# A change to a kernel

A Trainium2 kernel in Tile. Each change is traced through the code before it is run; then its result is given, and at the end why.

## The inputs

From the reference program:

~~~python
D_MODEL = 2048
BATCH = 1
SEQ = 256
DEPTH = 1
D_MLSTM = D_MODEL // 2
N_MLSTM_HEADS = 4
DV_HEAD = D_MLSTM // N_MLSTM_HEADS
DQK_HEAD = DV_HEAD // 2
D_QK = N_MLSTM_HEADS * DQK_HEAD
MLSTM_CHUNK = 128
CONV_WIDTH = 4
D_GMLP = D_MODEL - D_MLSTM
N_GMLP_GROUPS = 8
GMLP_GROUP = D_GMLP // N_GMLP_GROUPS
SPATIAL_CHUNK = 128
D_FF = 5632
N_SUBLAYERS = 3
N_MOD = 3
EPS = 1e-6
D_IN = 2 * D_QK + 2 * D_MLSTM + 2 * N_MLSTM_HEADS + 2 * D_GMLP
SPLITS = tuple(np.cumsum([D_QK, D_QK, D_MLSTM, D_MLSTM, N_MLSTM_HEADS, N_MLSTM_HEADS, D_GMLP])[:].tolist())
kernel_name = "hymba_style_mlstm_gmlp_macaron_adaln"
_first_inputs = setup_inputs
_narrow_inputs = setup_inputs
~~~

The reference program's inputs, by name, type and shape:

~~~text
x: float32 [1, 256, 2048]
c: float32 [1, 2048]
w_ada: float32 [1, 2048, 18432]
b_ada: float32 [1, 18432]
g_pre: float32 [1, 3, 2048]
g_post: float32 [1, 3, 2048]
w_ff_gate: float32 [1, 2, 2048, 5632]
w_ff_up: float32 [1, 2, 2048, 5632]
w_ff_down: float32 [1, 2, 5632, 2048]
w_in: float32 [1, 2048, 5128]
conv_w: float32 [1, 4, 1024]
conv_b: float32 [1, 1024]
b_igate: float32 [1, 4]
b_fgate: float32 [1, 4]
g_mhnorm: float32 [1, 4, 256]
gmlp_ln_g: float32 [1, 1024]
gmlp_ln_b: float32 [1, 1024]
w_spatial: float32 [1, 8, 128, 128]
b_spatial: float32 [1, 8, 128]
w_out: float32 [1, 2048, 2048]
~~~

## The kernel

This version passes the check below.

~~~python
from contextlib import ExitStack
import concourse.bass as bass
import concourse.tile as tile
from concourse import mybir
from concourse.masks import make_identity
from concourse._compat import with_exitstack
F32 = mybir.dt.float32
F32R = mybir.dt.float32r
AF = mybir.ActivationFunctionType
ALU = mybir.AluOpType
AX = mybir.AxisListType
P = 128
D = 2048
S = 256
NT = S // P
NK = D // P
FF = 5632
FB = 512
NBLK = FF // FB
EPS = 1e-6
H = 4
DV = 256
DM = 1024
BIG = 1.0e30
Q0, K0, V0, O0, G0, U0, GV0 = 0, 512, 1024, 2048, 3072, 3080, 4104
@with_exitstack
def tile_layer(
    ctx: ExitStack,
    tc: tile.TileContext,
    x, c, w_ada, b_ada, g_pre, g_post, w_ff_gate, w_ff_up, w_ff_down, w_in,
    conv_w, conv_b, b_igate, b_fgate, g_mhnorm, gmlp_ln_g, gmlp_ln_b,
    w_spatial, b_spatial, w_out, out,
):
    nc = tc.nc
    x, out, c = x[0], out[0], c[0]
    w_ada, b_ada, g_pre, g_post = w_ada[0], b_ada[0], g_pre[0], g_post[0]
    w_ff_gate, w_ff_up, w_ff_down = w_ff_gate[0], w_ff_up[0], w_ff_down[0]
    w_in, w_out, conv_w, conv_b = w_in[0], w_out[0], conv_w[0], conv_b[0]
    b_igate, b_fgate, g_mhnorm = b_igate[0], b_fgate[0], g_mhnorm[0]
    gmlp_ln_g, gmlp_ln_b = gmlp_ln_g[0], gmlp_ln_b[0]
    w_spatial, b_spatial = w_spatial[0], b_spatial[0]
    hpool = ctx.enter_context(tc.tile_pool(name="hpool", bufs=1))
    NW = 4
    wsp = ctx.enter_context(tc.tile_pool(name="wsp", bufs=NW))
    big = ctx.enter_context(tc.tile_pool(name="big", bufs=1))
    rawp = ctx.enter_context(tc.tile_pool(name="rawp", bufs=8))
    tp = ctx.enter_context(tc.tile_pool(name="tp", bufs=6))
    adap = ctx.enter_context(tc.tile_pool(name="adap", bufs=2))
    bigv = ctx.enter_context(tc.tile_pool(name="bigv", bufs=1))
    cpool = ctx.enter_context(tc.tile_pool(name="cpool", bufs=1))
    sm = ctx.enter_context(tc.tile_pool(name="sm", bufs=2))
    psp = ctx.enter_context(tc.tile_pool(name="psp", bufs=8, space=bass.MemoryType.PSUM))
    uid = [0]
    def nm(s):
        uid[0] += 1
        return f"{s}_{uid[0]}"
    def ps():
        return psp.tile([P, 512], F32, tag="ps", name=nm("ps"))
    def t2(shape=(P, 512), dtype=F32):
        return tp.tile(list(shape), dtype, tag="t2", name=nm("t2"))
    def small(shape, tag):
        return sm.tile(list(shape), F32, tag=tag, name=nm(tag))
    free_slots = list(range(9))
    VSLOT = 4
    class Half:
        def __init__(self, t):
            self.t = xt[:, t, :]
        def free(self):
            pass
    class Slot:
        def __init__(self, shape, dtype=F32):
            self.i = free_slots.pop(0)
            pool = bigv if self.i == VSLOT else big
            self.t = pool.tile(list(shape), dtype, tag=f"s{self.i}", name=nm("big"))
        def free(self):
            free_slots.append(self.i)
    ident = cpool.tile([P, P], F32, name="ident")
    make_identity(nc, ident)
    ones = cpool.tile([P, P], F32, name="ones")
    nc.gpsimd.memset(ones, 1.0)
    onesr = cpool.tile([P, P], F32R, name="onesr")
    nc.scalar.copy(onesr, ones)
    nhalf = cpool.tile([P, 8], F32, name="nhalf")
    nc.gpsimd.memset(nhalf, -0.5)
    xt = cpool.tile([P, NT, D], F32, name="xt")
    v2r, v1r = t2((64, P)), t2((P, P))
    nc.sync.dma_start(xt[:, 0, :], x[0:P, :])
    nc.sync.dma_start(v2r[0:16], c.rearrange("(k p) -> k p", p=P))
    nc.sync.dma_start(xt[:, 1, :], x[P:2 * P, :])
    nc.sync.dma_start(v2r[16:64], g_pre.rearrange("j (k p) -> (j k) p", p=P))
    nc.sync.dma_start(v1r, b_ada[0:P * P].rearrange("(k p) -> k p", p=P))
    v1 = cpool.tile([P, P], F32, name="v1")
    v2 = cpool.tile([P, 64], F32, name="v2")
    v3 = cpool.tile([P, 48], F32, name="v3")
    cs = cpool.tile([P, NK], F32, name="cs")
    pt = ps()
    nc.tensor.transpose(pt[:, 0:64], v2r, ident[0:64, 0:64])
    nc.scalar.activation(cs, pt[:, 0:16], AF.Silu)
    nc.vector.tensor_copy(v2, pt[:, 0:64])
    pt = ps()
    nc.tensor.transpose(pt[:, 0:P], v1r, ident)
    nc.vector.tensor_copy(v1, pt[:, 0:P])
    hh = hpool.tile([P, NK, S], F32R, name="hh")
    hl = hpool.tile([P, NK, S], F32R, name="hl")
    am = cpool.tile([P, 3, NK], F32, name="am")
    bm = cpool.tile([P, 3, NK], F32, name="bm")
    gg = [None]
    last_split = [None]
    floor = [None, None]
    last_update = [None]
    def behind(ins, other):
        if other is not None:
            tc.add_manual_dep(ins.ins, other.ins.name, mybir.DependencyInfo(
                mybir.DependencyClass.NoSync, mybir.DependencyReason.DATA), reason="order")
    def ada_sums(runs, n):
        acc = adap.tile([P, 2, 512], F32, tag="acc", name=nm("acc"))
        nk = 512 // n
        for k0 in range(0, NK, nk):
            raw = rawp.tile([P, nk, 2, n], F32, tag="raw", name=nm("raw"))
            if runs[1] == runs[0] + n:
                nc.sync.dma_start(
                    raw.rearrange("p k r n -> p k (r n)"),
                    w_ada[k0 * P:(k0 + nk) * P, runs[0]:runs[0] + 2 * n].rearrange("(k p) n -> p k n", p=P))
            else:
                for r in range(2):
                    nc.sync.dma_start(
                        raw[:, :, r, :], w_ada[k0 * P:(k0 + nk) * P, runs[r]:runs[r] + n].rearrange(
                            "(k p) n -> p k n", p=P))
            yield acc
            for j in range(nk):
                k = k0 + j
                a = acc[:, :, 0:n]
                if k == 0:
                    ins = nc.vector.tensor_scalar(a, raw[:, j, :, :], cs[:, 0:1], None, op0=ALU.mult)
                else:
                    ins = nc.vector.scalar_tensor_tensor(
                        a, raw[:, j, :, :], cs[:, k:k + 1], a, op0=ALU.mult, op1=ALU.add)
                if j == 0:
                    behind(ins, last_split[0])
    def ada_cols(a, r, c0, n):
        sub, kind = r // 3, r % 3
        m0, m = c0 // P, n // P
        pa = ps()
        for i in range(m):
            nc.tensor.transpose(pa[:, i * P:(i + 1) * P], a[:, i * P:(i + 1) * P], ident)
        bias = v1[:, r * NK + m0:r * NK + m0 + m]
        dst = (bm if kind == 0 else am)[:, sub, m0:m0 + m]
        nc.vector.tensor_reduce(out=dst, in_=pa[:, 0:n].rearrange("p (m k) -> p m k", k=P), axis=AX.X, op=ALU.add)
        if kind == 0:
            nc.vector.tensor_tensor(out=dst, in0=dst, in1=bias, op=ALU.add)
        else:
            nc.vector.scalar_tensor_tensor(dst, dst, 1.0, bias, op0=ALU.add, op1=ALU.add)
            gp = v2[:, 16 + sub * NK + m0:16 + sub * NK + m0 + m]
            nc.vector.tensor_tensor(out=dst, in0=dst, in1=gp, op=ALU.mult)
    def ada_row(a, sub, c0):
        if gg[0] is None:
            gg[0] = Slot((P, D))
        br = t2((1, 512))
        nc.sync.dma_start(br, b_ada[(3 * sub + 2) * D + c0:(3 * sub + 2) * D + c0 + 512].unsqueeze(0))
        gpb = t2()
        nc.sync.dma_start(gpb, g_post[sub, c0:c0 + 512].partition_broadcast(P))
        nc.vector.tensor_tensor(out=a[0:1, :], in0=a[0:1, :], in1=br, op=ALU.add)
        ah, al = t2(dtype=F32R), t2(dtype=F32R)
        split_act(ah, al, a)
        yield
        pa = ps()
        nc.tensor.matmul(pa, onesr, ah, start=True, stop=False)
        nc.tensor.matmul(pa, onesr, al, start=False, stop=True)
        nc.vector.scalar_tensor_tensor(
            gg[0].t[:, c0:c0 + 512], pa, 0.5 if sub != 1 else 1.0, gpb, op0=ALU.mult, op1=ALU.mult)
        yield
    def ada_unit(r, half):
        c0 = half * 1024
        for acc in ada_sums((r * D + c0, r * D + c0 + 512), 512):
            yield
        for i in range(2):
            if r % 3 == 2:
                pending.append(ada_row(acc[:, i, :], r // 3, c0 + i * 512))
            else:
                later(ada_cols, acc[:, i, :], r, c0 + i * 512, 512)
    class Side:
        def __init__(self, units, n_main):
            self.gens = [ada_unit(r, half) for r, half in units]
            self.rate = 8.0 * len(units) / max(1, n_main)
            self.credit = 0.0
        def step(self):
            self.credit += self.rate
            while self.credit >= 1.0 and self.gens:
                self.credit -= 1.0
                self._one()
        def _one(self):
            while self.gens:
                try:
                    next(self.gens[0])
                    return
                except StopIteration:
                    self.gens.pop(0)
        def drain(self):
            while self.gens:
                self._one()
            flush()
    side = [None]
    pending = []
    def later(fn, *args):
        def one():
            fn(*args)
            yield
        pending.append(one())
    def pump():
        while pending:
            g = pending.pop(0)
            try:
                next(g)
            except StopIteration:
                continue
            pending.insert(0, g)
            return
    def flush():
        while pending:
            pump()
    FULL = [(0, 4, 0), (4, 4, 4), (8, 4, 8), (12, 4, 12)]
    def load_w(src, k0, c0, w):
        raw = rawp.tile([P, 2, 512], F32, tag="raw", name=nm("raw"))
        nc.sync.dma_start(
            raw[:, :, 0:w], src[k0 * P:(k0 + 2) * P, c0:c0 + w].rearrange("(k p) n -> p k n", p=P))
        return raw
    def split_w(rawv, slot, w):
        if slot is None:
            wh = wsp.tile([P, 2, 512], F32R, tag="wh", name=nm("wh"))
            wl = wsp.tile([P, 2, 512], F32R, tag="wl", name=nm("wl"))
        else:
            wh, wl = slot[:, 0], slot[:, 1]
        wh, wl = wh[:, :, 0:w], wl[:, :, 0:w]
        behind(nc.scalar.copy(wh, rawv), floor[1])
        last_split[0] = nc.vector.tensor_tensor(out=wl, in0=rawv, in1=wh.bitcast(F32), op=ALU.subtract)
        behind(last_split[0], floor[0])
        return wh, wl
    def w_tiles(src, segs, c0, slots=(), w=512):
        i = 0
        for k0, nk, at in segs:
            for half in range(nk // 2):
                raw = load_w(src, at + 2 * half, c0, w)
                wh, wl = split_w(raw[:, :, 0:w], slots[i] if i < len(slots) else None, w)
                i += 1
                for j in range(2):
                    yield k0 + half * 2 + j, wh[:, j, :], wl[:, j, :]
                pump()
                if side[0] is not None:
                    side[0].step()
    def mm3(o, lh, ll, rh, rl, start, stop):
        nc.tensor.matmul(o, lh, rh, start=start, stop=False, skip_group_check=True)
        nc.tensor.matmul(o, lh, rl, start=False, stop=False, skip_group_check=True)
        nc.tensor.matmul(o, ll, rh, start=False, stop=stop, skip_group_check=True)
    def hold(src, segs, c0, nw):
        n = sum(nk for _, nk, _ in segs) // 2
        slots = [Slot((P, 2, 2, 512), F32R) for _ in range(n - nw)]
        return list(w_tiles(src, segs, c0, [None] * min(n, nw) + [s_.t for s_ in slots])), slots
    def proj_t(src, c0):
        banks = [ps(), ps()]
        for k, wh, wl in w_tiles(src, FULL, c0):
            for m in range(4):
                o = banks[m // 2][:, (m % 2) * S:(m % 2 + 1) * S]
                mm3(o, wh[:, m * P:(m + 1) * P], wl[:, m * P:(m + 1) * P],
                    hh[:, k, :], hl[:, k, :], k == 0 and m % 2 == 0, k == NK - 1)
        return banks
    def tok_mm(k, wh, wl, t, bank, first=0, last=NK - 1):
        mm3(bank, hh[:, k, t * P:(t + 1) * P], hl[:, k, t * P:(t + 1) * P], wh, wl, k == first, k == last)
    def proj_tok(src, c0, begun=None, w=512, segs=FULL, banks=None, first=0):
        if begun is not None:
            banks, segs = begun[0], FULL[begun[1]:]
        banks = banks or [ps(), ps()]
        last = segs[-1][0] + segs[-1][1] - 1
        for k, wh, wl in w_tiles(src, segs, c0, w=w):
            for t in range(NT):
                tok_mm(k, wh, wl, t, banks[t][:, 0:w], first, last)
        return banks
    def split_act(dh, dl, src):
        act = nc.scalar.copy(dh, src)
        return nc.vector.tensor_tensor(out=dl, in0=src, in1=dh.bitcast(F32), op=ALU.subtract), act
    def parts():
        p = small((P, 8), "parts")
        nc.gpsimd.memset(p[:, 3:4], EPS)
        return p
    def sumsq(p, q, src):
        junk = t2()
        nc.scalar.activation(junk, src, AF.Square, scale=float(D) ** -0.5, accum_out=p[:, q + q // 3:q + q // 3 + 1])
    def rstd_of(p):
        nc.vector.tensor_reduce(out=p[:, 5:6], in_=p[:, 0:4], axis=AX.X, op=ALU.add)
        nc.vector.tensor_tensor(out=p[:, 6:7], in0=p[:, 4:5], in1=p[:, 5:6], op=ALU.add)
        r = small((P, 1), "rstd")
        nc.gpsimd.tensor_tensor(out=r, in0=p[:, 6:7], in1=nhalf[:, 0:1], op=ALU.pow)
        return r
    def modulate(sub, k0, nk, src, n0, n1, act):
        w = n1 - n0
        hp = t2()[:, 0:nk * w].rearrange("p (k s) -> p k s", s=w)
        for j in range(nk):
            a, b = am[:, sub, k0 + j:k0 + j + 1], bm[:, sub, k0 + j:k0 + j + 1]
            sv = src[:, j * w:(j + 1) * w]
            if act:
                nc.scalar.activation(hp[:, j, :], sv, AF.Identity, bias=b, scale=a)
            else:
                nc.vector.tensor_scalar(hp[:, j, :], sv, a, b, op0=ALU.mult, op1=ALU.add)
        return split_act(hh[:, k0:k0 + nk, n0:n1], hl[:, k0:k0 + nk, n0:n1], hp)
    def x_sumsq(t):
        xp = parts()
        for q in range(4):
            sumsq(xp, q, xt[:, t, q * 512:(q + 1) * 512])
        return rstd_of(xp)
    def normed(t, q, r, after=None):
        n = t2()
        behind(nc.vector.tensor_scalar(n, xt[:, t, q * 512:(q + 1) * 512], r, None, op0=ALU.mult), after)
        return n
    def to_h(sub, t, q, n):
        for i in range(0, 4, 2):
            pn = ps()
            for j in range(2):
                nc.tensor.transpose(pn[:, j * P:(j + 1) * P], n[:, (i + j) * P:(i + j + 1) * P], ident)
            ins = modulate(sub, q * 4 + i, 2, pn, t * P, (t + 1) * P, i == 2)
        return ins
    def pre_norm_q(sub, q, rs, act=False):
        modulate_q(sub, q, transposed_q(q, rs), act)
    def transposed_q(q, rs):
        ns = [normed(t, q, rs[t]) for t in range(NT)]
        pns = [ps(), ps()]
        for k in range(4):
            for t in range(NT):
                transposed_to(pns, k, t, ns[t])
        return pns
    def transposed_to(pns, k, t, n):
        nc.tensor.transpose(pns[k // 2][:, (k % 2) * S + t * P:(k % 2) * S + (t + 1) * P], n[:, k * P:(k + 1) * P], ident)
    def modulate_q(sub, q, pns, act):
        for k2 in range(2):
            modulate(sub, q * 4 + k2 * 2, 2, pns[k2], 0, S, act or k2 == 1)
    def post_norm_t(y, t, r, z, last, xin):
        z3 = z(t)
        xp = None if last else parts()
        for q in range(4):
            c0 = q * 512
            last_update[0] = nc.vector.scalar_tensor_tensor(
                xt[:, t, c0:c0 + 512], z3 if q == 3 else y[t].t[:, c0:c0 + 512], r, xin[t].t[:, c0:c0 + 512],
                op0=ALU.mult, op1=ALU.add)
            if last:
                nc.sync.dma_start(out[t * P:(t + 1) * P, c0:c0 + 512], xt[:, t, c0:c0 + 512])
            else:
                sumsq(xp, q, xt[:, t, c0:c0 + 512])
        return None if last else rstd_of(xp)
    def times_gg(y, t, q, src=None):
        ys = y[t].t[:, q * 512:(q + 1) * 512]
        z = t2() if q == 3 else ys
        nc.vector.tensor_tensor(out=z, in0=ys if src is None else src, in1=gg[0].t[:, q * 512:(q + 1) * 512], op=ALU.mult)
        return z
    def early_w(src, c0, w):
        if src is None:
            return None
        tiles = []
        for half, h in enumerate((hh, hl)):
            raw = load_w(src, 2 * half, c0, w)
            v = h[:, 8:16, :].rearrange("p (a j u) s -> p a j (u s)", a=2, j=2)
            wh, wl = split_w(raw[:, :, 0:w], v, w)
            tiles += [(2 * half + j, wh[:, j, :], wl[:, j, :]) for j in range(2)]
        return tiles
    def boundary(last_mm, evac, times_g, xin, y, yp, free, early, ahead, nxt, src=None, c0=None, w=512):
        kept = [] if nxt is None else early + list(w_tiles(src, [(4, 2 * ahead, 4)], c0, w=w))
        last_mm(0)
        evac(0)
        r = rstd_of(yp[0])
        r0 = post_norm_t(y, 0, r, times_g, nxt is None, xin)
        if nxt is None:
            last_mm(1)
            evac(1)
            r = rstd_of(yp[1])
            post_norm_t(y, 1, r, times_g, True, xin)
            return None
        if ahead == 1:
            floor[0] = last_update[0]
            kept += list(w_tiles(src, [(6, 2, 6)], c0, w=w))
        n0 = [normed(0, q, r0) for q in range(2)]
        last_mm(1)
        for s_ in free:
            s_.free()
        banks = [ps(), ps()]
        evac(1)
        r = rstd_of(yp[1])
        to_h(nxt, 0, 0, n0[0])
        to_h(nxt, 0, 1, n0[1])
        for k, wh, wl in kept:
            tok_mm(k, wh, wl, 0, banks[0][:, 0:w])
        r1 = post_norm_t(y, 1, r, times_g, False, xin)
        pq = [[ps(), ps()] for _ in range(2)]
        for q in range(2):
            n = normed(0, 2 + q, r0, last_update[0])
            for k in range(4):
                transposed_to(pq[q], k, 0, n)
        n1 = [normed(1, q, r1) for q in range(2)]
        to_h(nxt, 1, 0, n1[0])
        floor[:] = to_h(nxt, 1, 1, n1[1])
        for k, wh, wl in kept[:4]:
            tok_mm(k, wh, wl, 1, banks[1][:, 0:w])
        n = normed(1, 2, r1)
        for k in range(4):
            transposed_to(pq[0], k, 1, n)
        modulate_q(nxt, 2, pq[0], False)
        for k, wh, wl in kept[4:]:
            tok_mm(k, wh, wl, 1, banks[1][:, 0:w])
        n = normed(1, 3, r1)
        for k in range(4):
            transposed_to(pq[1], k, 1, n)
        modulate_q(nxt, 3, pq[1], False)
        for s_ in y + xin + gg:
            s_.free()
        gg[0] = None
        return banks, 2
    def to_g(g, gts):
        for i in range(2):
            pg = ps()
            for j in range(2):
                for t in range(NT):
                    m = 2 * i + j
                    nc.tensor.transpose(pg[:, j * S + t * P:j * S + (t + 1) * P], gts[t][:, m * P:(m + 1) * P], ident)
            split_act(g.t[:, 0, 2 * i:2 * i + 2, :], g.t[:, 1, 2 * i:2 * i + 2, :],
                      pg.rearrange("p (k s) -> p k s", s=S))
            yield
    def swiglu_evac(g, gb, ub):
        gts = []
        for t in range(NT):
            sg, gt = t2(), t2()
            nc.scalar.activation(sg, gb[t], AF.Silu)
            nc.vector.tensor_tensor(out=gt, in0=sg, in1=ub[t], op=ALU.mult)
            gts.append(gt)
        yield
        yield
        yield from to_g(g, gts)
    def swiglu_sum(gb, ub, part):
        pv = part.t.rearrange("p k s -> p (k s)")
        gts = []
        for t in range(NT):
            sg, gt = t2(), t2()
            nc.vector.tensor_tensor(out=sg, in0=pv[:, t * 512:(t + 1) * 512], in1=gb[t], op=ALU.add)
            nc.scalar.activation(sg, sg, AF.Silu)
            nc.vector.tensor_tensor(out=gt, in0=pv[:, 1024 + t * 512:1024 + (t + 1) * 512], in1=ub[t], op=ALU.add)
            nc.vector.tensor_tensor(out=gt, in0=sg, in1=gt, op=ALU.mult)
            gts.append(gt)
        part.free()
        g = Slot((P, 2, 4, S), F32R)
        def rest():
            yield
            yield
            yield from to_g(g, gts)
        pending.append(rest())
        return g
    def ffn(idx, supers, begun, xin, nxt, nxt_src=None, nxt_c0=None, nxt_w=512):
        y = None
        yp = [parts() for _ in range(NT)]
        def evac_y(si, q, t, bank):
            ys = y[t].t[:, q * 512:(q + 1) * 512]
            if si == 0:
                nc.scalar.copy(ys, bank)
            else:
                nc.vector.tensor_tensor(out=ys, in0=ys, in1=bank, op=ALU.add)
            if si == len(supers) - 1:
                sumsq(yp[t], q, ys)
        for si, blocks in enumerate(supers):
            gs = []
            n = len(blocks)
            for b, segs, part, banks in blocks:
                if si == 0 and begun is not None and not gs:
                    gb = proj_tok(w_ff_gate[idx], b * FB, begun)
                    ub = proj_tok(w_ff_up[idx], b * FB)
                elif part is not None:
                    gb = proj_tok(w_ff_gate[idx], b * FB, segs=segs, first=segs[0][0])
                    ub = proj_tok(w_ff_up[idx], b * FB, segs=segs, first=segs[0][0])
                    flush()
                    gs.append(swiglu_sum(gb, ub, part))
                    continue
                else:
                    gb = proj_tok(w_ff_gate[idx], b * FB, segs=segs, banks=banks and banks[0])
                    ub = proj_tok(w_ff_up[idx], b * FB, segs=segs, banks=banks and banks[1])
                flush()
                gs.append(Slot((P, 2, 4, S), F32R))
                pending.append(swiglu_evac(gs[-1], gb, ub))
            if y is None:
                y = [Slot((P, D)) for _ in range(NT)] if xin[0].__class__ is Half else [Half(t) for t in range(NT)]
            rows = [(4 * i, 4, 4 * b[0]) for i, b in enumerate(blocks)]
            def mms(k, wh, wl, t):
                g = gs[k // 4].t
                mm3(banks[t], g[:, 0, k % 4, t * P:(t + 1) * P], g[:, 1, k % 4, t * P:(t + 1) * P],
                    wh, wl, k == 0, k == 4 * n - 1)
            for q in range(4):
                banks = [ps(), ps()]
                if si == len(supers) - 1 and q == 2:
                    for s_ in xin:
                        s_.t
                if si == len(supers) - 1 and q == 3:
                    flush()
                    if side[0] is not None:
                        side[0].drain()
                    early = early_w(nxt_src, nxt_c0, nxt_w)
                    kept, slots = hold(w_ff_down[idx], rows, q * 512, NW if nxt is None else 3)
                    def last_mm(t):
                        for k, wh, wl in kept:
                            mms(k, wh, wl, t)
                    return boundary(last_mm, lambda t: evac_y(si, q, t, banks[t]), lambda t: times_gg(y, t, q), xin, y, yp, slots + gs,
                                    early, 1, nxt, nxt_src, nxt_c0, nxt_w)
                else:
                    for k, wh, wl in w_tiles(w_ff_down[idx], rows, q * 512):
                        for t in range(NT):
                            mms(k, wh, wl, t)
                    for t in range(NT):
                        later(evac_y, si, q, t, banks[t])
                        if si == len(supers) - 1:
                            later(times_gg, y, t, q)
            if si < len(supers) - 1:
                for g in gs:
                    g.free()
    gate_up = (w_ff_gate[0], w_ff_up[0])
    rs = [x_sumsq(t) for t in range(NT)]
    def ada_pair(c0, n):
        for acc in ada_sums((D + c0, c0), n):
            yield
        for i in range(2):
            ada_cols(acc[:, i, 0:n], 1 - i, c0, n)
    ns = [normed(t, 0, rs[t]) for t in range(NT)]
    pns = [ps() for _ in range(4)]
    for k in range(4):
        for t in range(NT):
            nc.tensor.transpose(pns[k][:, t * P:(t + 1) * P], ns[t][:, k * P:(k + 1) * P], ident)
    for _ in ada_pair(0, 512):
        pass
    for k in range(4):
        ins = modulate(0, k, 1, pns[k], 0, S, k % 2 == 1)
        if k == 0:
            floor[0] = ins[0]
    def spill(part, u, banks):
        for i in range(2):
            nc.scalar.copy(part.t.rearrange("p k s -> p (k s)")[:, u * 1024 + i * 512:u * 1024 + (i + 1) * 512],
                           banks[i])
            yield
    class First:
        def __init__(self):
            self.credit = 0.0
            self.rate = 0.9
            self.q = 1
            self.gen = ada_pair(512, 512)
        def step(self):
            if self.gen is None:
                ffn0_side.step()
                return
            self.credit += self.rate
            while self.credit >= 1.0 and self.gen:
                self.credit -= 1.0
                self.one()
        def one(self):
            try:
                next(self.gen)
            except StopIteration:
                pre_norm_q(0, self.q, rs, True)
                self.q += 1
                self.gen = ada_pair(self.q * 512, 512) if self.q < 4 else None
                self.one() if self.gen else None
        def until(self, q):
            while self.q <= q:
                self.one()
    first = First()
    side[0] = first
    ffn0_side = Side([(r, i) for r in (3, 4, 2, 6) for i in range(2)], 97)
    supers = [[], [], []]
    for bs, n in (((0, 1, 2, 3, 4), 1), ((5, 6), 2), ((7,), 3)):
        first.until(n - 1)
        for b in bs:
            part = Slot((P, 8, S))
            supers[0 if n > 1 else 1 if b < 4 else 2].append((b, FULL[n:], part, None))
            for u in range(2):
                pending.append(spill(part, u, proj_tok(gate_up[u], b * FB, segs=FULL[:n])))
        first.rate = 1.0 if n == 1 else 0.67
    first.until(2)
    banks = [proj_tok(gate_up[u], 8 * FB, segs=FULL[:3]) for u in range(2)]
    supers[0].insert(0, (8, FULL[3:], None, banks))
    first.until(3)
    flush()
    supers[2] += [(b, FULL, None, None) for b in (9, 10)]
    side[0] = ffn0_side
    class Reload:
        def __init__(self, t):
            self.slot = None
            self.t_ = t
        @property
        def t(self):
            if self.slot is None:
                self.slot = Slot((P, D))
                nc.sync.dma_start(self.slot.t, x[self.t_ * P:(self.t_ + 1) * P, :])
            return self.slot.t
        def free(self):
            self.slot.free()
    xin = [Reload(t) for t in range(NT)]
    blocks = [(4718, 410), (4308, 410), (3896, 412), (3484, 412), (G0, 412)]
    begun = ffn(0, supers, None, xin, 1, w_in, *blocks[0])
    side[0] = None
    mix_side = Side([(5, 0), (5, 1), (7, 0), (7, 1)], 1)
    mix_side.rate = 0.35
    v3r = t2((48, P))
    nc.sync.dma_start(v3r[0:32], conv_w.rearrange("j (k p) -> (j k) p", p=P))
    nc.sync.dma_start(v3r[32:40], conv_b.rearrange("(k p) -> k p", p=P))
    nc.sync.dma_start(v3r[40:48], b_spatial)
    pt = ps()
    nc.tensor.transpose(pt[:, 0:48], v3r, ident[0:48, 0:48])
    nc.vector.tensor_copy(v3, pt[:, 0:48])
    lng = Slot((P, 2, DM))
    nc.sync.dma_start(lng.t[:, 0, :], gmlp_ln_g.partition_broadcast(P))
    nc.sync.dma_start(lng.t[:, 1, :], gmlp_ln_b.partition_broadcast(P))
    wst_s = Slot((P, 8, P))
    wst = wst_s.t
    wspr = Slot((P, 8, P))
    nc.sync.dma_start(wspr.t, w_spatial.rearrange("g t s -> t g s"))
    for i in range(2):
        pw = ps()
        for j in range(4):
            nc.tensor.transpose(pw[:, j * P:(j + 1) * P], wspr.t[:, i * 4 + j, :], ident)
        nc.scalar.copy(wst[:, i * 4:i * 4 + 4, :], pw.rearrange("p (g t) -> p g t", t=P))
    nc.gpsimd.affine_select(out=wst, in_=wst, pattern=[[0, 8], [1, P]], compare_op=ALU.is_ge,
                            fill=0.0, base=0, channel_multiplier=-1)
    wspr.free()
    gbias = cpool.tile([P, 8], F32, name="gbias")
    nc.sync.dma_start(gbias[:, 0:4], b_igate.partition_broadcast(P))
    nc.sync.dma_start(gbias[:, 4:8], b_fgate.partition_broadcast(P))
    gv = Slot((P, NT, DM))
    gu = Slot((P, NT, DM))
    gx = cpool.tile([P, NT, 8], F32, name="gx")
    def part_of(c0, w, lo, n):
        a, b = max(c0, lo), min(c0 + w, lo + n)
        return (a - c0, b - c0, a - lo, b - lo) if a < b else None
    def gated_norm(t):
        st = small((P, 2, 6), "bst")
        for i in range(2):
            nc.vector.bn_stats(out=st[:, i, :], in_=gv.t[:, t, i * 512:(i + 1) * 512])
        mv = small((P, 2), "bmv")
        nc.vector.bn_aggr(out=mv, in_=st)
        ve = small((P, 1), "bve")
        nc.vector.tensor_scalar(ve, mv[:, 1:2], EPS, None, op0=ALU.add)
        r = small((P, 1), "brs")
        nc.gpsimd.tensor_tensor(out=r, in0=ve, in1=nhalf[:, 0:1], op=ALU.pow)
        yield
        for i in range(2):
            gvs = gv.t[:, t, i * 512:(i + 1) * 512]
            nc.vector.tensor_scalar(gvs, gvs, mv[:, 0:1], r, op0=ALU.subtract, op1=ALU.mult)
            nc.vector.tensor_tensor(out=gvs, in0=gvs, in1=lng.t[:, 0, i * 512:(i + 1) * 512], op=ALU.mult)
            nc.vector.tensor_tensor(out=gvs, in0=gvs, in1=lng.t[:, 1, i * 512:(i + 1) * 512], op=ALU.add)
            yield
    for i, (c0, w) in enumerate(blocks):
        banks = proj_tok(w_in, c0, begun if i == 0 else None, w)
        side[0] = mix_side
        for t in range(NT):
            for lo, dst in ((GV0, gv), (U0, gu)):
                pt_ = part_of(c0, w, lo, DM)
                if pt_:
                    nc.scalar.activation(dst.t[:, t, pt_[2]:pt_[3]], banks[t][:, pt_[0]:pt_[1]], AF.Gelu_apprx_tanh)
            pt_ = part_of(c0, w, G0, 8)
            if pt_:
                nc.vector.tensor_tensor(out=gx[:, t, :], in0=banks[t][:, 0:8], in1=gbias, op=ALU.add)
        if i == 2:
            for t in range(NT):
                pending.append(gated_norm(t))
    flush()
    lng.free()
    ea = cpool.tile([P, NT, 4], F32, name="ea")
    lf = cpool.tile([P, NT, 4], F32, name="lf")
    ai = cpool.tile([P, NT, 4], F32, name="ai")
    a0b = cpool.tile([P, 4], F32, name="a0b")
    mprev = cpool.tile([P, 4], F32, name="mprev")
    em = cpool.tile([P, 8], F32, name="em")
    pp_s = Slot((P, 13, P))
    pp = pp_s.t[:, 0:12, :].rearrange("p (h a) l -> p h a l", a=3)
    umask = pp_s.t[:, 12, :]
    nc.gpsimd.affine_select(out=umask, in_=ones, pattern=[[1, P]], compare_op=ALU.is_ge,
                            fill=0.0, base=0, channel_multiplier=-1)
    def gates():
        nc.vector.scalar_tensor_tensor(ea, gx[:, :, 4:8], -1.0, gx[:, :, 4:8], op0=ALU.mult, op1=ALU.max)
        nc.scalar.activation(ea, ea, AF.Exp, scale=-1.0)
        nc.scalar.activation(ea, ea, AF.Ln, bias=1.0)
        nc.vector.tensor_scalar(lf, gx[:, :, 4:8], 0.0, None, op0=ALU.min)
        nc.vector.tensor_tensor(out=lf, in0=lf, in1=ea, op=ALU.subtract)
        yield
        dus = []
        for t in range(NT):
            du = t2()
            nc.vector.tensor_tensor(
                out=du.rearrange("p (h l) -> p h l", l=P), in0=umask.unsqueeze(1).to_broadcast([P, 4, P]),
                in1=lf[:, t, :].unsqueeze(2).to_broadcast([P, 4, P]), op=ALU.mult)
            dus.append(du)
        yield
        pb = ps()
        nc.tensor.matmul(pb[:, 0:8], umask, lf.rearrange("p t h -> p (t h)"), start=True, stop=True)
        nc.vector.tensor_tensor(out=ai, in0=gx[:, :, 0:4], in1=pb[:, 0:8].rearrange("p (t h) -> p t h", h=4),
                                op=ALU.subtract)
        dis = []
        for t in range(NT):
            di = t2()
            nc.vector.tensor_tensor(
                out=di.rearrange("p (h l) -> p h l", l=P), in0=ident.unsqueeze(1).to_broadcast([P, 4, P]),
                in1=ai[:, t, :].unsqueeze(2).to_broadcast([P, 4, P]), op=ALU.mult)
            dis.append(di)
        yield
        for t in range(NT):
            pbr, par = ps(), ps()
            nc.tensor.matmul(pbr, ones, dus[t], start=True, stop=True)
            nc.tensor.matmul(par, ones, dis[t], start=True, stop=True)
            ar, br, mr = t2(), t2(), t2()
            nc.scalar.copy(ar, par)
            nc.scalar.copy(br, pbr)
            yield
            for h in range(H):
                sl = slice(h * P, (h + 1) * P)
                nc.vector.tensor_tensor_scan(mr[:, sl], ar[:, sl], ar[:, sl],
                                             0.0 if t == 0 else mprev[:, h:h + 1], op0=ALU.max, op1=ALU.max)
            br3 = br.rearrange("p (h l) -> p h l", l=P)
            mr3 = mr.rearrange("p (h l) -> p h l", l=P)
            mm_ = t2()
            nc.gpsimd.affine_select(out=mm_.rearrange("p (h l) -> p h l", l=P), in_=mr3,
                                    pattern=[[0, 4], [1, P]], compare_op=ALU.is_ge, fill=BIG,
                                    base=0, channel_multiplier=-1)
            if t == 0:
                nc.vector.tensor_tensor(out=mprev, in0=br3[:, :, P - 1], in1=mr3[:, :, P - 1], op=ALU.add)
                nc.vector.tensor_tensor(out=a0b, in0=ai[:, 0, :], in1=br3[:, :, P - 1], op=ALU.add)
            mt = t2()
            nc.vector.tensor_tensor(out=mt, in0=mr, in1=br, op=ALU.add)
            for h in range(H):
                sl = slice(h * P, (h + 1) * P)
                nc.scalar.activation(pp[:, h, 2 * t, :], mm_[:, sl], AF.Exp, bias=ai[:, t, h:h + 1], scale=-1.0)
                if t == 1:
                    nc.scalar.activation(pp[:, h, 1, :], mr[:, sl], AF.Exp, bias=a0b[:, h:h + 1], scale=-1.0)
            yield
            pe = ps()
            for h in range(H):
                nc.tensor.transpose(pe[:, h * P:(h + 1) * P], mt[:, h * P:(h + 1) * P], ident)
            nc.scalar.activation(em[:, t * 4:t * 4 + 4], pe.rearrange("p (h l) -> p h l", l=P)[:, :, 0], AF.Exp,
                                 scale=-1.0)
            yield
    cat = [None] * 4
    def to_cat(src, base, k2):
        pc = ps()
        for j in range(2):
            k = k2 * 2 + j
            for t in range(NT):
                nc.tensor.transpose(pc[:, j * S + t * P:j * S + (t + 1) * P], src.t[:, t, k * P:(k + 1) * P], ident)
        split_act(cat[base].t[:, k2 * 2:k2 * 2 + 2, :], cat[base + 1].t[:, k2 * 2:k2 * 2 + 2, :],
                  pc.rearrange("p (k s) -> p k s", s=S))
    def spatial():
        for i in range(2):
            for t in range(NT):
                pz = ps()
                for j in range(4):
                    g = i * 4 + j
                    nc.tensor.matmul(pz[:, j * P:(j + 1) * P], wst[:, g, :], gv.t[:, t, g * P:(g + 1) * P],
                                     start=True, stop=True)
                for j in range(4):
                    g = i * 4 + j
                    us = gu.t[:, t, g * P:(g + 1) * P]
                    nc.vector.scalar_tensor_tensor(us, pz[:, j * P:(j + 1) * P], v3[:, 40 + g:41 + g], us,
                                                   op0=ALU.add, op1=ALU.mult)
                yield
        gv.free()
        wst_s.free()
        cat[2], cat[3] = Slot((P, 8, S), F32R), Slot((P, 8, S), F32R)
        for k2 in range(4):
            to_cat(gu, 2, k2)
            yield
        gu.free()
    qk = Slot((P, 8, S))
    def conv(i, banks):
        for m in range(4):
            ch = i * 4 + m
            srcp = banks[m // 2][:, (m % 2) * S:(m % 2 + 1) * S]
            dst = qk.t[:, ch, :]
            nc.vector.tensor_scalar(dst, srcp, v3[:, 24 + ch:25 + ch], v3[:, 32 + ch:33 + ch],
                                    op0=ALU.mult, op1=ALU.add)
            for j in (2, 1, 0):
                sh = 3 - j
                nc.vector.scalar_tensor_tensor(
                    dst[:, sh:S], srcp[:, 0:S - sh], v3[:, j * 8 + ch:j * 8 + ch + 1], dst[:, sh:S],
                    op0=ALU.mult, op1=ALU.add)
            nc.scalar.activation(dst, dst, AF.Silu)
            if m % 2:
                yield
    pending.append(gates())
    pending.append(spatial())
    for i in range(2):
        banks = proj_t(w_in, i * 512)
        pending.insert(0, conv(i, banks))
    vv = Slot((P, NT, H, DV + 1))
    nc.gpsimd.memset(vv.t[:, :, :, DV:DV + 1], 1.0)
    mix_side.rate = 0.6
    def v_half(i):
        banks = proj_tok(w_in, V0 + i * 512)
        for t in range(NT):
            nc.scalar.copy(vv.t[:, t, 2 * i:2 * i + 2, 0:DV], banks[t].rearrange("p (h e) -> p h e", e=DV))
    v_half(0)
    flush()
    sps = []
    def scores():
        for h in range(H):
            pS = ps()
            nc.tensor.matmul(pS[:, 0:S], qk.t[:, 4 + h, 0:P], qk.t[:, h, :], start=True, stop=True)
            nc.tensor.matmul(pS[:, S:S + P], qk.t[:, 4 + h, P:S], qk.t[:, h, P:S], start=True, stop=True)
            sp = t2((P, 384))
            nc.vector.scalar_tensor_tensor(
                sp, pS[:, 0:384], float(P) ** -0.5, pp[:, h, :, :].rearrange("p a l -> p (a l)"),
                op0=ALU.mult, op1=ALU.mult)
            sps.append(sp)
            yield
    pending.append(scores())
    v_half(1)
    flush()
    qk.free()
    pp_s.free()
    mix_side.rate = 0.9
    so = Slot((P, NT, DM))
    gmb = Slot((P, DM))
    nc.sync.dma_start(gmb.t, g_mhnorm.rearrange("h e -> (h e)").partition_broadcast(P))
    num = Slot((P, NT, H, DV))
    den = cpool.tile([P, NT, H], F32, name="den")
    nsq = cpool.tile([P, NT, 4], F32, name="nsq")
    rec = cpool.tile([P, 8], F32, name="rec")
    qv = cpool.tile([P, 8], F32, name="qv")
    fac = cpool.tile([P, 8], F32, name="fac")
    def values():
        for h in range(H):
            sp = sps[h]
            pn = [ps()[:, 0:DV + 1] for _ in range(NT)]
            nc.tensor.matmul(pn[0], sp[:, 0:P], vv.t[:, 0, h, :], start=True, stop=True)
            nc.tensor.matmul(pn[1], sp[:, P:2 * P], vv.t[:, 0, h, :], start=True, stop=False)
            nc.tensor.matmul(pn[1], sp[:, 2 * P:3 * P], vv.t[:, 1, h, :], start=False, stop=True)
            for t in range(NT):
                nc.scalar.copy(num.t[:, t, h, :], pn[t][:, 0:DV])
                nc.vector.tensor_copy(den[:, t, h:h + 1], pn[t][:, DV:DV + 1])
                junk = t2((P, DV))
                nc.scalar.activation(junk, num.t[:, t, h, :], AF.Square, accum_out=nsq[:, t, h:h + 1])
            yield
        dn = den.rearrange("p t h -> p (t h)")
        nc.vector.scalar_tensor_tensor(rec, dn, -1.0, dn, op0=ALU.mult, op1=ALU.max)
        nc.vector.tensor_tensor(out=rec, in0=rec, in1=em, op=ALU.max)
        nc.vector.reciprocal(out=rec, in_=rec)
        nc.vector.tensor_tensor(out=qv, in0=nsq.rearrange("p t h -> p (t h)"), in1=rec, op=ALU.mult)
        nc.vector.tensor_tensor(out=qv, in0=qv, in1=rec, op=ALU.mult)
        nc.vector.tensor_scalar(qv, qv, 1.0 / DV, EPS, op0=ALU.mult, op1=ALU.add)
        nc.gpsimd.tensor_tensor(out=qv, in0=qv, in1=nhalf, op=ALU.pow)
        nc.vector.tensor_tensor(out=fac, in0=qv, in1=rec, op=ALU.mult)
        yield
    pending.append(values())
    for i in range(2):
        banks = proj_tok(w_in, O0 + i * 512)
        for t in range(NT):
            ss = so.t[:, t, i * 512:(i + 1) * 512]
            nc.scalar.activation(ss, banks[t], AF.Sigmoid)
            nc.vector.tensor_tensor(out=ss, in0=ss, in1=gmb.t[:, i * 512:(i + 1) * 512], op=ALU.mult)
    flush()
    vv.free()
    gmb.free()
    cat[0], cat[1] = Slot((P, 8, S), F32R), Slot((P, 8, S), F32R)
    def heads():
        for h in range(H):
            hs = slice(h * DV, (h + 1) * DV)
            for t in range(NT):
                nc.vector.scalar_tensor_tensor(so.t[:, t, hs], num.t[:, t, h, :], fac[:, t * 4 + h:t * 4 + h + 1],
                                               so.t[:, t, hs], op0=ALU.mult, op1=ALU.mult)
            if h:
                to_cat(so, 0, h - 1)
                yield
        to_cat(so, 0, H - 1)
        yield
    yp = [parts() for _ in range(NT)]
    y = None
    def wo_mm(k, wh, wl, t, bank):
        ch, cl = cat[2 * (k // 8)].t, cat[2 * (k // 8) + 1].t
        mm3(bank, ch[:, k % 8, t * P:(t + 1) * P], cl[:, k % 8, t * P:(t + 1) * P], wh, wl, k == 8, k == 7)
    def wo_half(q, half, banks):
        for k, wh, wl in w_tiles(w_out, FULL[2:] if half == 0 else FULL[:2], q * 512):
            for t in range(NT):
                wo_mm(k, wh, wl, t, banks[t])
    def wo_evac(q, t, bank):
        sumsq(yp[t], q, bank)
    mix_side.rate = 1.0
    pending.append(heads())
    b0 = [ps(), ps()]
    wo_half(0, 0, b0)
    flush()
    num.free()
    so.free()
    y = [Slot((P, D)) for _ in range(NT)]
    for q in range(4):
        banks = b0 if q == 0 else [ps(), ps()]
        if q:
            wo_half(q, 0, banks)
        if q < 3:
            wo_half(q, 1, banks)
            for t in range(NT):
                later(wo_evac, q, t, banks[t])
                later(times_gg, y, t, q, banks[t])
        else:
            flush()
            side[0].drain()
            early = early_w(w_ff_gate[1], 0, 512)
            kept, slots = hold(w_out, FULL[:2], q * 512, 2)
            def last_mm(t):
                for k, wh, wl in kept:
                    wo_mm(k, wh, wl, t, banks[t])
            side[0] = None
            begun = boundary(last_mm, lambda t: wo_evac(q, t, banks[t]),
                             lambda t: times_gg(y, t, q, banks[t]), [Half(t) for t in range(NT)], y, yp, slots + cat,
                             early, 2, 2, w_ff_gate[1], 0)
    side[0] = Side([(8, i) for i in range(2)], 100)
    whole = [(b, FULL, None, None) for b in range(NBLK)]
    ffn(1, [whole[0:4], whole[4:8], whole[8:11]], begun, [Half(t) for t in range(NT)], None)
_INS = ["x", "c", "w_ada", "b_ada", "g_pre", "g_post", "w_ff_gate", "w_ff_up", "w_ff_down", "w_in",
        "conv_w", "conv_b", "b_igate", "b_fgate", "g_mhnorm", "gmlp_ln_g", "gmlp_ln_b",
        "w_spatial", "b_spatial", "w_out"]
_OUTS = [((1, 256, 2048), "float32")]
def kernel(**inputs):
    import numpy as _np
    import concourse.bacc as _bacc
    import concourse.tile as _tile
    from concourse import mybir as _mybir
    from concourse.bass_utils import run_bass_kernel_spmd as _run
    nc = _bacc.Bacc("TRN2", target_bir_lowering=False, num_devices=1)
    arrays, args = {}, []
    for name in _INS:
        a = _np.ascontiguousarray(inputs[name])
        arrays[f"in_{name}_dram"] = a
        args.append(nc.dram_tensor(f"in_{name}_dram", a.shape, _mybir.dt.from_np(a.dtype), kind="ExternalInput").ap())
    for i, (shape, dtype) in enumerate(_OUTS):
        dt = _mybir.dt.from_np(_np.dtype(dtype))
        args.append(nc.dram_tensor(f"out_{i}_dram", shape, dt, kind="ExternalOutput").ap())
    with _tile.TileContext(nc) as tc:
        tile_layer(tc, *args)
    r = _run(nc, [arrays], core_ids=[0])
    return r.results[0]["out_0_dram"]
~~~

## The check

Each version is built for the chip and then run in the instruction-level simulator with its race detector on. The run must end, and the outputs must be finite and agree with the reference within bounds. A version can fail by a data race, a semaphore race, a deadlock, NaN or inf, wrong values, a read of memory that it has not written, or a refusal by the build. The simulator fills memory that was never written with NaN and refuses most reads of bytes that still belong to an earlier tile. Tile gives a tile its slot at its first write; tiles of one tag take their slots in the order in which the code first writes them, while other ready work may be reordered; a deadlock over slots is found when the kernel is built.

## Change 1, to the kernel above

~~~diff
--- before.py
+++ after.py
@@ -410,6 +410,19 @@
             s_.free()
         gg[0] = None
         return banks, 2
+    def to_g_blocks(g, gts):
+        gf = adap.tile([P, 4, S], F32, tag="acc", name=nm("gf"))
+        for t in range(NT):
+            g3 = gts[t].rearrange("p (m c) -> p m c", c=P)
+            for b in range(4):
+                for q in range(4):
+                    nc.vector.transpose(gf[q * 32:(q + 1) * 32, :, t * P + b * 32:t * P + (b + 1) * 32],
+                                        g3[b * 32:(b + 1) * 32, :, q * 32:(q + 1) * 32])
+                if b % 2:
+                    yield
+        for i in range(2):
+            split_act(g.t[:, 0, 2 * i:2 * i + 2, :], g.t[:, 1, 2 * i:2 * i + 2, :], gf[:, 2 * i:2 * i + 2, :])
+            yield
     def to_g(g, gts):
         for i in range(2):
             pg = ps()
@@ -420,7 +433,7 @@
             split_act(g.t[:, 0, 2 * i:2 * i + 2, :], g.t[:, 1, 2 * i:2 * i + 2, :],
                       pg.rearrange("p (k s) -> p k s", s=S))
             yield
-    def swiglu_evac(g, gb, ub):
+    def swiglu_evac(g, gb, ub, blocks):
         gts = []
         for t in range(NT):
             sg, gt = t2(), t2()
@@ -429,7 +442,7 @@
             gts.append(gt)
         yield
         yield
-        yield from to_g(g, gts)
+        yield from (to_g_blocks if blocks else to_g)(g, gts)
     def swiglu_sum(gb, ub, part):
         pv = part.t.rearrange("p k s -> p (k s)")
         gts = []
@@ -477,7 +490,7 @@
                     ub = proj_tok(w_ff_up[idx], b * FB, segs=segs, banks=banks and banks[1])
                 flush()
                 gs.append(Slot((P, 2, 4, S), F32R))
-                pending.append(swiglu_evac(gs[-1], gb, ub))
+                pending.append(swiglu_evac(gs[-1], gb, ub, idx == 1))
             if y is None:
                 y = [Slot((P, D)) for _ in range(NT)] if xin[0].__class__ is Half else [Half(t) for t in range(NT)]
             rows = [(4 * i, 4, 4 * b[0]) for i, b in enumerate(blocks)]
~~~

### Trace

1. The diff, hunk by hunk.
   - Hunk 1 adds `to_g_blocks(g, gts)`. It takes a `[P, 4, S]` F32 tile `gf` from `adap` under tag "acc", does 2 x 4 x 4 `nc.vector.transpose` calls from `gts` into `gf`, yields after each odd `b`, then makes two `split_act` calls into `g.t`, with a yield after each. It uses no PSUM.
   - Hunk 2 gives `swiglu_evac` a parameter `blocks`.
   - Hunk 3 chooses `to_g_blocks` or `to_g` by it.
   - Hunk 4 passes `idx == 1`, so only the second FFN changes. `swiglu_sum` keeps `to_g`.

2. Shape and space of `gf`. It takes 4 x 256 x 4 = 4096 bytes per partition. The existing tile of that tag is `[P, 2, 512]` F32, also 4096 bytes. The tag is sized to its largest member, so the pool does not grow.

3. Is the index map right? For q, b, t the source is `g3[b*32:(b+1)*32, :, q*32:(q+1)*32]`, which is tokens b*32+j, column block m, channels q*32+i. The destination is partitions q*32+i, block m, column t*128+b*32+j.
   - First trip (t=0, b=0, q=0): channels 0..31 onto partitions 0..31, columns 0..31.
   - Middle trip (t=0, b=2, q=1): tokens 64..95, channels 32..63 onto partitions 32..63, columns 64..95.
   - Last trip (t=1, b=3, q=3): tokens 96..127 of the second half onto partitions 96..127, columns 224..255.

   `to_g` puts channel c of block m on partition c, at column t*P + token, so the layouts agree. The four `m` groups are each 32 x 32, and the Trainium skill's VectorE page says this engine transposes independent 32 x 32 blocks. Over all trips `gf` is completely written: 4 partition groups, 4 blocks, 8 column groups. The layout closes correct.

4. Are the operands legal? Source and destination are both F32 in SBUF, with start partitions at multiples of 32. Each transpose has one tensor input, so the two-input quadrant hang does not arise. `split_act` then reads `gf` from SBUF on ScalarE and VectorE into F32R `g.t`, with matching shape `[P, 2, S]`. Nothing here is refused on the printed lines.

5. Can tag "acc" with `bufs=2` lock up? In FFN 1 the other users are the accumulators of `Side([(8, i) for i in range(2)], 100)`. Its rate is 0.16 per step, and a unit yields 16 times, so the second accumulator is first written more than 100 steps in. If `gf` and the first accumulator are both live then, the new accumulator waits for one release. The operations that finish `gf` need only `gts` and `g.t`, and none needs the later accumulator. Other ready work may be reordered past the waiting write, so no cycle shows.

6. Is `g.t` written before the matmuls that read it? The number of generator calls decides this, because instructions are traced as `pump()` advances. The old `swiglu_evac` with `to_g`:
   - call 1 writes `gts` and yields;
   - call 2 passes the second bare `yield`;
   - call 3 makes the first `split_act`;
   - call 4 makes the second.

   The new one:
   - calls 1 and 2 are the same;
   - call 3 covers t=0, b=0,1;
   - call 4 covers t=0, b=2,3;
   - call 5 covers t=1, b=0,1;
   - call 6 covers t=1, b=2,3;
   - call 7 makes the first `split_act` into `g.t[:, 0/1, 0:2, :]`;
   - call 8 makes the second, into `2:4`.

   The first write of `g.t` has moved from call 3 to call 7.

7. How many pumps come before the first read? For blocks that are not last in their super, the next block's gate and up projections give 16 pumps (12 at the fewest), and `flush()` follows before the next append. Those blocks close.

   For the last block, after `pending.append(swiglu_evac(gs[-1], gb, ub, idx == 1))` the code goes straight to the down projection, with no `flush()` between. The `flush()` just before the append emptied `pending`, so this generator is at the head. Anything the side adds is appended behind it, and `pump()` reinserts the unfinished generator at the front.

8. The down loop, first super of FFN 1 (`whole[0:4]`, n = 4), q = 0. `rows` is (0,4,0), (4,4,4), (8,4,8), (12,4,12). `w_tiles` makes 8 trips, each yielding two values of k; `pump()` runs only after both have been consumed.
   - Trip 0: k = 0, 1 reads `gs[0]`; then call 1.
   - Trip 1: k = 2, 3; then call 2.
   - Trip 2: k = 4, 5 reads `gs[1]`; then call 3, the first writes of `gf`.
   - Trip 3: k = 6, 7; then call 4.
   - Trip 4: k = 8, 9 reads `gs[2]`; then call 5.
   - Trip 5: k = 10, 11; then call 6.
   - Trip 6: k = 12, 13. `mms` evaluates `g = gs[k // 4].t`, which is `gs[3]`, and issues `mm3` on `g[:, 0, 0, ...]`, `g[:, 1, 0, ...]`, then k % 4 = 1. Only six calls have run, so no `split_act` into `gs[3].t` has been traced. Call 7 follows this trip.
   - Trip 7: k = 14, 15 reads `g[:, :, 2:4]`; call 8, which writes them, comes after.

   With `to_g`, call 4 ended at trip 3, two whole trips ahead of the k = 12 read. The new generator is late by one trip for each half.

9. Does anything else write those bytes, or repair the order? `gs[3]` is a fresh `Slot((P, 2, 4, S), F32R)`, and its tile object has no write other than the two `split_act` calls. Tile's dependencies follow traced accesses: a read traced before the write cannot wait for it, and the later write is ordered after the read instead. Tile also gives a slot at the first write, so at trip 6 this tile owns no written bytes at all. The suspicion holds to the failure, independent of schedule, because the order comes from Python generators alone.

10. The remaining supers. `whole[4:8]` repeats the same count. `whole[8:11]` has n = 3: block 10 is read at k = 8..11 on trips 4 and 5, after four and five calls, again before call 7. FFN 0 takes `to_g` everywhere and is unaffected.

11. Weighing. The transposed layout, the space and the "acc" tag hold. The certain fault is that the down projection reads `gs[3].t` before any instruction has written it, first met in q = 0 of the first super of FFN 1. NaN outputs would only be a consequence of letting such a read through. The forecast is a read of a tile that was never written.

Verdict before the run: it reads memory that it has not written, or goes out of bounds (chance of passing: 4 in 100).

### Result

The version read memory that it had not written, or went out of bounds.

~~~text
RuntimeError: Attempt to read data for sbuf tensor big_2179_11098 (id: 1940) accessed memory that's potentially conflicting with
  - big_1749_8844 (line 74, id: 1554)
~~~

## Trying a fix

Steps 6 to 10 found this fault. The message's big_2179_11098 is likely the last block's `gs` tile, and big_1749_8844 an earlier tile on its bytes. Both `split_act` calls must precede their readers in every super; dropping the yields after odd `b` restores calls 3 and 4.

~~~diff
--- before.py
+++ after.py
@@ -419,6 +419,4 @@
                     nc.vector.transpose(gf[q * 32:(q + 1) * 32, :, t * P + b * 32:t * P + (b + 1) * 32],
                                         g3[b * 32:(b + 1) * 32, :, q * 32:(q + 1) * 32])
-                if b % 2:
-                    yield
         for i in range(2):
             split_act(g.t[:, 0, 2 * i:2 * i + 2, :], g.t[:, 1, 2 * i:2 * i + 2, :], gf[:, 2 * i:2 * i + 2, :])
~~~

Call 3 now makes all 32 transposes and the first `split_act`, call 4 the second. With n = 4 the reads start at trip 6, with n = 3 at trip 4, after four calls, so both close. The "acc" tag still has two slots: one side accumulator and one `gf` at a time, without a cycle. The main remaining risk is the result of `nc.vector.transpose` on three-dimensional patterns, which the first fault may have hidden. Chance of passing: 86 in 100.

The patched version passed the check.

The pass confirms the recount of pump calls and, for build and simulator, the transposes and the "acc" tag; the patched version was not run on a chip. The patch cures the fault: both writes are traced before their readers. It gives up the interleaving, since all 32 transposes now fall in one call. A `flush()` after the last append would mend the order too (not run).

## Why change 1 failed

A read must follow its write in traced order. That comes from Tile's dependency tracking, and the trip count comes from the code. Before the change, `to_g` made its two `split_act` calls as calls 3 and 4, which precede the first read even in the three-block super. A chip would be harmed: no write of that tile comes before the matmul, so it would use another tile's data.

The trace in hindsight. Steps 6 to 10 decided it, and the recount agrees, including the three-block super, read on trips 4 and 5.

One step is false in a detail. Step 7 says "16 pumps (12 at the fewest)": a block that follows another in the second FFN takes `FULL` for gate and up, 8 + 8 = 16 always. Twelve belongs to the first block with `begun`, which has no block before it. The closing stands.

The patched version keeps the transposes, the index map and tag "acc", so the result settles steps 3 to 5 for build and simulator. No second fault showed.

To carry over. When a generator stepped by a pump gains yields, count the pump calls before the first read of what it writes, for the shortest consumer loop as well as the longest.
